# A change to a kernel

A Trainium2 kernel in raw Bass. Each change is traced through the code before it is run; then its result is given, and at the end why.

## The inputs

From the reference program:

~~~python
D_MODEL = 1024
BATCH = 1
SEQ = 256
DEPTH = 2
MEM_LEN = 256
EPS = 1e-6
MIX_WIDTH = D_MODEL
GROUP_WIDTH = MIX_WIDTH // 4
GLA_HEADS = 4
GLA_DV = GROUP_WIDTH // GLA_HEADS
GLA_DK = GLA_DV // 2
GLA_RANK = 16
GLA_TAU = 16.0
GLA_CHUNK = 64
POOL_WINDOWS = (2, 4, 8, 16)
POOL_GROUPS = len(POOL_WINDOWS)
POOL_CG = GROUP_WIDTH // POOL_GROUPS
DSA_HEADS = 4
DSA_DH = GROUP_WIDTH // DSA_HEADS
IDX_HEADS = 8
IDX_DIM = 32
DSA_TOPK_MAX = 256
DSA_QBLOCK = 128
SGU_GROUPS = 4
SGU_CHUNK = 128
SGU_CG = GROUP_WIDTH // SGU_GROUPS
REL_BUCKETS = 32
REL_MAX_DIST = 128
XA_HEADS = 4
XA_DH = 64
D_FF = 2816
N_EXPERTS = 8
TOP_K = 2
D_FF_EXPERT = 3584
IN_SPLITS = (
    GLA_HEADS * GLA_DK, GLA_HEADS * GLA_DK, GROUP_WIDTH, GROUP_WIDTH, GLA_RANK,
    GROUP_WIDTH,
    GROUP_WIDTH, GROUP_WIDTH, GROUP_WIDTH, IDX_HEADS * IDX_DIM, IDX_DIM, IDX_HEADS,
    2 * GROUP_WIDTH,
)
IN_WIDTH = sum(IN_SPLITS)
kernel_name = 'hybrid_parallel_group_block'
F32 = jnp.float32
~~~

The reference program's inputs, by name, type and shape:

~~~text
x: float32 [1, 256, 1024]
mem: float32 [1, 256, 1024]
rel_bias: float32 [32, 4]
final_norm: float32 [1024]
norm_mix: float32 [2, 1024]
w_in: float32 [2, 1024, 2616]
gla_wa2: float32 [2, 16, 128]
gla_ba: float32 [2, 128]
gla_norm: float32 [2, 256]
pool_w: float32 [2, 4, 64, 64]
pool_b: float32 [2, 4, 64]
pool_scale: float32 [2, 256]
sgu_ln_g: float32 [2, 256]
sgu_ln_b: float32 [2, 256]
sgu_w: float32 [2, 4, 128, 128]
sgu_b: float32 [2, 4, 128]
w_out: float32 [2, 1024, 1024]
norm_xa: float32 [2, 1024]
norm_mem: float32 [2, 1024]
xa_wq: float32 [2, 1024, 256]
xa_wkv: float32 [2, 1024, 512]
xa_wo: float32 [2, 256, 1024]
norm_ffn: float32 [2, 1024]
ffn_w1: float32 [1, 1024, 2816]
ffn_w3: float32 [1, 1024, 2816]
ffn_w2: float32 [1, 2816, 1024]
router: float32 [1, 1024, 8]
moe_w1: float32 [1, 8, 1024, 3584]
moe_w3: float32 [1, 8, 1024, 3584]
moe_w2: float32 [1, 8, 3584, 1024]
~~~

## The kernel

This version passes the check below. Parts that the changes do not touch are left out, as marked.

~~~python
import math
from contextlib import ExitStack
import numpy as np
import concourse.bass as bass
from concourse import mybir
P = 128
F32 = mybir.dt.float32
F32R = mybir.dt.float32r
I32 = mybir.dt.int32
U8 = mybir.dt.uint8
ALU = mybir.AluOpType
ACT = mybir.ActivationFunctionType
AX = mybir.AxisListType.X
SEQ, D, DEPTH, MEM = 256, 1024, 2, 256
TT = SEQ // P
KT = D // P
GW = 256
EPS = 1e-6
HEADS = 4
GLA_DK, GLA_DV, GLA_RANK, CHUNK = 32, 64, 16, 64
IDX_HEADS, IDX_DIM, TOPK = 8, 32, 64
DH = 64
WINDOWS = (2, 4, 8, 16)
PAD = 16
N_EXP, FE, FF = 8, 3584, 2816
BUCKETS, MAX_DIST = 32, 128
IN_W = 2616
RING = 7
LAYER_TURNS = 5
JOB_TURNS = 3
FC = 512
NCH = FE // FC
MAX_JOBS = N_EXP + 3
PIECE, NB = 1024, 4
QP = 4096 // PIECE
JOB_UNITS = [(1, 0), (3, 0)] + [x for c in range(1, NCH) for x in ((1, c), (3, c), (2, c - 1))] + [(2, NCH - 1)]
UNIT_OF = {x: u for u, x in enumerate(JOB_UNITS)}
JOB_PIECES = QP * len(JOB_UNITS)
def after(unit):
    return QP * UNIT_OF[unit] + QP - 1 + NB
FFN_TILES = (4, 3, 3, 3, 3, 3, 3)
NEG, MARK, HALF = -3.0e38, -3.4e38, -3.2e38
C_AQ, C_AV, C_AG, C_LR, C_BU = 0, 256, 512, 768, 784
C_CQ, C_CK, C_CV, C_QI, C_KI, C_WI, C_UV = 1040, 1296, 1552, 1808, 2064, 2096, 2104
IN_UNITS = ((C_QI, C_UV), (0, 512), (C_AG, C_BU), (C_CQ, C_CV), (C_CV, C_QI), (C_BU, C_CQ), (C_UV, IN_W))
U_QI, U_A, U_AG, U_CQ, U_CV, U_BU, U_UV = range(7)
U_WKV, U_WOUT, U_WQ, U_WO = 0, 1, 5, 6
WOUT_ORDER = (1, 0, 3, 2)
R_MIX, R_XA, R_MEM, R_FFN, R_BA, R_PB, R_PS, R_SB, N_ROWS = 0, 8, 16, 24, 32, 33, 35, 37, 41
CONST = {}
# ... lines 51 to 55 left out
CONST_W = _at
def shape_constants():
# ... lines 58 to 60 left out
    def put(name, v):
        c[:, CONST[name][0]:CONST[name][1]] = v
# ... lines 63 to 77 left out
    gla = np.ascontiguousarray(np.tile(gla[:, None, :], (1, HEADS, 1)).reshape(P, HEADS * P)).astype(np.float32)
# ... lines 79 to 87 left out
def build(nc, A, out):
    ctx = ExitStack()
    with ctx:
        def sb(name, shape, dt=F32):
            return ctx.enter_context(nc.sbuf_tensor(name, shape, dt))
        def sem(name):
            return ctx.enter_context(nc.semaphore(name))
        ring = sb("ring", [P, RING, 4096])
# ... lines 96 to 98 left out
        base = nc.sbuf_base
        xnT = sb("xnT", [P, KT, SEQ])
        mixT = xnT
        memT = sb("memT", [P, KT, MEM])
        qidx = sb("qidx", [P, 1024])
        qT = sb("qT", [P, 2, SEQ])
        kT = sb("kT", [P, 2, SEQ])
# ... lines 106 to 109 left out
        glab = sb("glab", [P, 512])
        kdec = sb("kdec", [P, 512])
        Sst = sb("Sst", [P, 3, GW])
        bu = sb("bu", [P, 2, PAD + SEQ])
        pw1 = sb("pw1", [P, 2, PAD + SEQ])
        stretch = nc.sbuf_base - base
        def over(name, shape):
            n = 4 * int(np.prod(shape[1:]))
            assert over.at + n <= stretch
            t = nc.alloc_sbuf_tensor_at(name, shape, F32R, offset=base + over.at, align_bytes=32)
            over.at += n
            return t
        over.at = 0
        w_hi, w_lo = over("w_hi", [P, NB, PIECE]), over("w_lo", [P, NB, PIECE])
        xg_hi, xg_lo = over("xg_hi", [P, KT, P]), over("xg_lo", [P, KT, P])
        at_hi, at_lo = over("at_hi", [P, 4, P]), over("at_lo", [P, 4, P])
        pw2 = sb("pw2", [P, 2, PAD + SEQ])
        uvg = sb("uvg", [P, TT, 512])
        bias = sb("bias", [P, HEADS, 256])
        r2 = sb("r2", [P, 2048])
        bc = sb("bc", [P, 3, GW])
        wsT = sb("wsT", [P, 4, P])
        pwbd = sb("pwbd", [P, 2, P])
        wa2 = sb("wa2", [GLA_RANK, P])
        prow = sb("prow", [N_ROWS, P])
        pcol = sb("pcol", [P, N_ROWS])
        routw = sb("routw", [P, KT, N_EXP])
        wis = sb("wis", [P, TT, IDX_HEADS])
        score = sb("score", [P, 2, 256])
        m8 = sb("m8", [P, 8])
        tick = sb("tick", [P, 2])
        zeros = sb("zeros", [P, GW])
        kxT = sb("kxT", [P, 2, MEM])
        vx = sb("vx", [P, 2, GW])
        st = sb("st", [P, 96])
        tabi = sb("tabi", [1, 16], I32)
        jobt = sb("jobt", [P, TT, 2, MAX_JOBS + 1])
        def cc(name, a=0, b=None):
            lo, hi = CONST[name]
            return cst[:, lo + a:hi if b is None else lo + b]
        ident = cc("ident")
        ps = [ctx.enter_context(nc.psum_tensor(f"bank{i}", [P, 512], F32)) for i in range(8)]
        def v3(t, a, b, x):
            return t[:, a:b].rearrange("p (x y) -> p x y", x=x)
        def xT(kt):
            return ps[kt // 2][:, 256 * (kt % 2):256 * (kt % 2) + 256]
# ... lines 156 to 172 left out
        osq = v3(kdec, 0, 512, 2)
        vn = uvg[:, :, 256:512]
        oxT = kT
        f_sil, f_act = v3(glab, 0, 512, 2), v3(kdec, 0, 512, 2)
        xnf = xnT[:, :, :].rearrange("p k m -> p (k m)")
        j_sil = [t[:, :, :].rearrange("p a b -> p (a b)") for t in (kxT, vx)]
        j_act = pw2[:, :, :].rearrange("p a b -> p (a b)")[:, 0:FC]
        yrow = uvg[:, :, :].rearrange("p a b -> p (a b)")
        hot, hotg, hotgT = (bc[:, i, :].rearrange("p (t s) -> p t s", t=2) for i in range(3))
        fnorm = bias[:, :, :].rearrange("p h x -> p (h x)")
# ... lines 183 to 188 left out
        names = """loaded_h loaded_mem loaded_const loaded_par loaded_fnorm bias_rows bias_hank stored v_chain a_chain
            g_chain bias_ps hank_ps bias_done h_upd ss_ready ms_ready rstd_ready xr_ready xT_ps xT_v xT_a
            par_free zeroed wkv_scaled pcol_ps pcol_done wsm_done ws_ps ws_done la_ready ls_ready b_ready
            eb_ready qe_ready r2_zero qbd_done kd_ready att_ps att_done kd_ps kdr_done kv_ps s_ready o_ps osq
            ms_gla r_gla og_done pool_out vms vr vn_done sg_ps od_done pt1_ps pt0_ps pt1_v pt1_a pt0_v pv_ps
            oc_done mt_ps mt_v mt_a xpv_ps ox_done xo_ps xo_done f_h f_s f_a  rlog_ps top_diff top_exp
            sel_ready rank_ps jobs_ready j_h1 j_h3 j_s j_a j_tps j_th j_t j_yps j_yv j_ya j_g j_gps j_gtps j_gh j_gl
            j_gt j_c1 j_cv loaded_nffn hi_ready lo_ready piece_free fin_ms fin_r fin scored dots_ps rel lg p xmx xp xpt_ps xpt_a lg_ps xlg_ps xpt_v""".split()
        S = {n: sem(n) for n in names}
        arrived = [sem(f"arrived{i}") for i in range(RING)]
        slot_free = [sem(f"slot_free{i}") for i in range(RING)]
        GROUPS = ("qi", "ki", "a", "av", "lr", "ag", "logit", "q", "k", "cv", "bu", "uv0", "uv1", "kx", "vx", "y", "xq", "wout", "xout")
        ENDS = {"ki": (U_QI, 0), "av": (U_A, 0), "ag": (U_AG, 0), "k": (U_CQ, 0), "cv": (U_CV, 0), "bu": (U_BU, 0),
# ... lines 202 to 205 left out
        rev = nc.dram_tensor("bias_scratch", (HEADS, 384), F32, kind="Internal")
        block = ctx.enter_context(nc.Block())
        def chain(eng, s):
            n = [0]
            def link(ins):
                n[0] += 1
                ins.then_inc(s, 1)
                eng.wait_ge(s, n[0])
            def restart():
                n[0] = 0
                eng.sem_clear(s)
            return link, restart
        def rows(ap, n):
            return ap.rearrange("(r c) -> r c", c=P)
        @block.sync
        def _(sp):
            sp.dma_start(xr, A["mem"][0].rearrange("(t p) d -> p t d", p=P)).then_inc(S["loaded_mem"], 16)
            sp.dma_start(h[:, :, :], A["x"][0].rearrange("(t p) d -> p t d", p=P)).then_inc(S["loaded_h"], 16)
            sp.dma_start(cst[:, :], consts).then_inc(S["loaded_const"], 16)
            sp.dma_start(uvg[:, 1, :], glam).then_inc(S["loaded_const"], 16)
            sp.dma_start(routw[:, :, :], A["router"][0].rearrange("(k p) e -> p k e", p=P)).then_inc(S["loaded_const"], 16)
            sp.dma_start(gla[0:BUCKETS, 0:384], onehot).then_inc(S["loaded_const"], 16)
            sp.dma_start(kdec[0:BUCKETS, 0:HEADS], A["rel_bias"]).then_inc(S["loaded_const"], 16)
            sp.dma_start(glab[:, 0:P], flip).then_inc(S["loaded_const"], 16)
            with sp.Fori(0, DEPTH) as layer:
                lay = bass.ds(layer, 1)
# ... lines 232 to 251 left out
                def unit(t, s, dst, src):
                    sp.wait_ge(slot_free[s], 1)
                    sp.wait_ge(slot_free[s], turn[t])
                    sp.dma_start(dst, src).then_inc(arrived[s], 16)
# ... lines 256 to 278 left out
            def job_loads(j, e):
                turns = [sp.snap(j * JOB_TURNS + (2 * LAYER_TURNS - 3 + t + 1)) for t in range(JOB_TURNS)]
                ex = bass.ds(e, 1)
                for u, (w, c) in enumerate(JOB_UNITS):
                    slot = ring[:, u % RING, :]
                    sp.wait_ge(slot_free[u % RING], 1)
                    sp.wait_ge(slot_free[u % RING], turns[u // RING])
                    if w == 2:
                        dst, src = v3(slot, 0, 4096, 4), A["moe_w2"][0, ex, FC * c:FC * c + FC, :]
                    else:
                        dst, src = v3(slot, 0, 4096, KT), A[f"moe_w{w}"][0, ex, :, FC * c:FC * c + FC]
                    sp.dma_start(dst, src.rearrange("e (k p) c -> p (e k) c", p=P)).then_inc(arrived[u % RING], 16)
# ... lines 291 to 306 left out
        def _(gp):
            link, restart = chain(gp, S["g_chain"])
            def take_wait():
                link(gp.tensor_tensor(tick[:, 0:1], tick[:, 1:2], tick[:, 1:2], ALU.add))
            link(gp.memset(tick[:, :], 0.0))
            gp.memset(zeros[:, :], 0.0).then_inc(S["zeroed"], 1)
            link(gp.memset(bu[:, :, 0:PAD], 0.0))
            link(gp.memset(pw1[:, :, 0:PAD], 0.0))
            link(gp.memset(pw2[:, :, 0:PAD], 0.0))
            gp.memset(pwbd[:, :, :], 0.0).then_inc(S["par_free"], 1)
            gp.wait_ge(S["zeroed"], 1)
            gp.wait_ge(S["loaded_const"], 96)
            link(gp.tensor_copy(gmask[:, :], uvg[:, 1, :]))
            with gp.Fori(0, DEPTH) as layer:
                L1 = gp.snap(layer + 1)
                first, second = gp.snap(layer * 2 + 1), gp.snap(layer * 2 + 2)
                landed1 = gp.snap(layer * (16 * LAYER_TURNS) + 32)
                restart()
                gp.wait_ge(S["scored"], second)
                take_wait()
                gp.memset(r2[:, :], 0.0).then_inc(S["r2_zero"], 1)
                gp.wait_ge(S["pcol_done"], L1)
                gp.wait_ge(arrived[U_WKV], landed1)
                take_wait()
                for k in range(KT):
                    w = ring[:, U_WKV, 512 * k:512 * k + 512]
                    i = gp.tensor_scalar(w, w, pcol[:, R_MEM + k:R_MEM + k + 1], None, ALU.mult)
                i.then_inc(S["wkv_scaled"], 1)
                gp.wait_ge(g_ev["bu"], L1)
                t1 = slice(PAD, PAD + SEQ)
                def shifted(k):
                    return slice(PAD - k, PAD + SEQ - k)
                inv = v3(cc("inv"), 0, 512, 2)
                def mean_less_self(src, p0, m):
                    link(gp.tensor_tensor(src[p0:p0 + 64, m, t1], src[p0:p0 + 64, m, t1], inv[p0:p0 + 64, m, :],
                                          ALU.mult))
                    return gp.tensor_tensor(bu[p0:p0 + 64, m, t1], src[p0:p0 + 64, m, t1], bu[p0:p0 + 64, m, t1],
                                            ALU.subtract)
                link(gp.tensor_tensor(pw1[:, :, t1], bu[:, :, t1], bu[:, :, shifted(1)], ALU.add))
                link(gp.tensor_tensor(pw2[:, :, t1], pw1[:, :, t1], pw1[:, :, shifted(2)], ALU.add))
                link(mean_less_self(pw1, 0, 0))
                link(mean_less_self(pw2, 64, 0))
                link(gp.tensor_tensor(pw1[:, 1, t1], pw2[:, 1, t1], pw2[:, 1, shifted(4)], ALU.add))
                link(gp.tensor_tensor(pw2[:, 1, t1], pw1[:, 1, t1], pw1[:, 1, shifted(8)], ALU.add))
                link(mean_less_self(pw1, 0, 1))
                mean_less_self(pw2, 64, 1).then_inc(S["pool_out"], 1)
                gp.wait_ge(S["pool_out"], L1)
        @block.scalar
        def _(act):
            link, restart = chain(act, S["a_chain"])
            def norm(src, junk, n, g0):
                link(act.activation(junk, src[:, 0, :], ACT.Square, accum_out=ss[:, 0:1]))
                act.activation(junk, src[:, 1, :], ACT.Square, accum_out=ss[:, 1:2]).then_inc(S["ss_ready"], 1)
                act.wait_ge(S["ms_ready"], n)
                act.activation(rs, ms, ACT.Sqrt).then_inc(S["rstd_ready"], 1)
                act.wait_ge(S["xT_ps"], n)
                dst = memT if g0 is None else xnT
                for kt in range(KT // 2, KT):
                    i = act.activation(dst[:, kt, :], xT(kt), ACT.Copy,
                                       scale=1.0 if g0 is None else pcol[:, g0 + kt:g0 + kt + 1])
                i.then_inc(S["xT_a"], 1)
# ... lines 368 to 379 left out
            with act.Fori(0, DEPTH) as layer:
# ... lines 381 to 383 left out
                def group(name):
                    act.wait_ge(g_ps[name], ended[ENDS[name][1]] if name in ENDS else L1)
# ... lines 386 to 388 left out
                def out_of(name, dst, src, func=ACT.Copy):
                    group(name)
                    act.activation(dst, src, func).then_inc(g_ev[name], 1)
# ... lines 392 to 465 left out
                for t in range(TT):
                    act.wait_ge(S["xpt_ps"], second if t else first)
                    act.activation(pT_x[t][:, 4:8, :], v3(ps[5 + 2 * t], 0, 512, 4), ACT.Copy)\
                       .then_inc(S["xpt_a"], 1)
                act.wait_ge(S["h_upd"], hv[2])
                norm(h, r2[:, 0:1024], nv[2], R_FFN)
                with act.If(layer < 1):
                    for f in range(FF // P):
                        act.wait_ge(S["f_h"], f + 1)
                        act.activation(f_sil[:, f % 2, :], ps[f % 2][:, 0:256], ACT.Silu).then_inc(S["f_s"], 1)
            act.wait_ge(S["top_diff"], 1)
            act.activation(s_e, s_d, ACT.Exp).then_inc(S["top_exp"], 1)
            act.wait_ge(S["jobs_ready"], 1)
            n_jobs = act.value_load(tabi[0:1, 0:1], min_val=N_EXP, max_val=MAX_JOBS)
            def gather_hi(n):
                act.wait_ge(S["j_gps"], n)
                for b in range(2):
                    i = act.activation(xg_hi[:, 4 * b:4 * b + 4, :], v3(ps[2 + b], 0, 512, 4), ACT.Copy)
                i.then_inc(S["j_gh"], 1)
            def yrow_out(n):
                act.wait_ge(S["j_yps"], n)
                act.activation(yrow[:, 512:1024], ps[7][:, :], ACT.Copy).then_inc(S["j_ya"], 1)
            def transposed(n):
                act.wait_ge(S["j_tps"], n)
                act.activation(at_hi[:, :, :], v3(ps[4], 0, 512, 4), ACT.Copy).then_inc(S["j_th"], 1)
            gather_hi(1)
            with act.Fori(0, n_jobs) as j:
                cn = [act.snap(j * NCH + (c + 1)) for c in range(NCH)]
                j1, j2, pieces = act.snap(j + 1), act.snap(j + 2), act.snap(j * JOB_PIECES)
                landed = [act.snap(j * (16 * JOB_TURNS) + 16 * (2 * LAYER_TURNS - 3 + t + 1)) for t in range(JOB_TURNS)]
                for i in range(JOB_PIECES):
                    if i == NB - 1:
                        yrow_out(j1)
                    for c in range(NCH):
                        if i == after((1, c)):
                            act.wait_ge(S["j_h1"], cn[c])
                            act.activation(j_sil[c % 2], ps[2 * (c % 2)][:, :], ACT.Silu).then_inc(S["j_s"], 1)
                        if c < NCH - 1 and i == after((1, c + 1)) + 1:
                            transposed(cn[c])
# ... lines 505 to 517 left out
        def _(dve):
            link, restart = chain(dve, S["v_chain"])
            mult, add, sub, amax, amin = ALU.mult, ALU.add, ALU.subtract, ALU.max, ALU.min
            def inverse_mean(dst, src, n):
                link(dve.tensor_scalar(dst, src, 1.0 / n, EPS, mult, add))
                return dve.reciprocal(dst, dst)
            def norm(src, n, g0):
                dve.wait_ge(S["ss_ready"], n)
                inverse_mean(ms, ss, D).then_inc(S["ms_ready"], 1)
                dve.wait_ge(S["rstd_ready"], n)
                for t in range(TT):
                    i = dve.tensor_scalar(xr[:, t, :], src[:, t, :], rs[:, t:t + 1], None, mult)
                i.then_inc(S["xr_ready"], 1)
                dve.wait_ge(S["xT_ps"], n)
                dst = memT if g0 is None else xnT
                for kt in range(KT // 2):
                    i = dve.tensor_scalar(dst[:, kt, :], xT(kt),
                                          1.0 if g0 is None else pcol[:, g0 + kt:g0 + kt + 1], None, mult)
                i.then_inc(S["xT_v"], 1)
            def add_rows(banks):
                for k, b in enumerate(banks):
                    dst = h[:, k // 2, 512 * (k % 2):512 * (k % 2) + 512]
                    i = dve.tensor_tensor(dst, dst, ps[b][:, :], add)
                return i
# ... lines 542 to 545 left out
            with dve.Fori(0, DEPTH) as layer:
# ... lines 547 to 549 left out
                def group(name):
                    dve.wait_ge(g_ps[name], ended[ENDS[name][1]] if name in ENDS else L1)
# ... lines 552 to 554 left out
                def out_of(name, dst, src):
                    group(name)
                    dve.tensor_copy(dst, src).then_inc(g_ev[name], 1)
# ... lines 558 to 677 left out
                dve.tensor_copy(mixT[:, 4:6, :], v3(ps[5], 0, 512, 2)).then_inc(S["mt_v"], 1)
# ... lines 679 to 695 left out
                for t in range(TT):
                    i = dve.tensor_tensor(v3(oc[:, t, :], 0, 256, 4), v3(ps[2 * t], 0, 256, 4),
                                          s_rec[:, 4 * t:4 * t + 4].unsqueeze(2).broadcast_to([P, 4, DH]), mult)
                i.then_inc(S["ox_done"], 1)
                dve.wait_ge(S["xo_ps"], L1)
                dve.tensor_copy(oxT[:, :, :], v3(ps[1], 0, 512, 2)).then_inc(S["xo_done"], 1)
                group("xout")
                add_rows((4, 5, 6, 7)).then_inc(S["h_upd"], 1)
                dve.wait_ge(S["h_upd"], nv[1])
                norm(h, nv[2], R_FFN)
                with dve.If(layer < 1):
                    for f in range(FF // P):
                        dve.wait_ge(S["f_s"], f + 1)
                        dve.tensor_tensor(f_act[:, f % 2, :], f_sil[:, f % 2, :], ps[f % 2][:, 256:512], mult)\
                           .then_inc(S["f_a"], 1)
                    dve.wait_ge(slot_free[RING - 1], LAYER_TURNS + 1)
                    add_rows((4, 5, 6, 7)).then_inc(S["h_upd"], 1)
                    dve.wait_ge(S["h_upd"], 4)
            restart()
            scf = score[:, :, :].rearrange("p a b -> p (a b)")
            def r3(i):
                return v3(scf, 16 * i, 16 * i + 16, 2)
            lg, eq, k1, lg2, k2, sel, gate, pos, tmp = (r3(i) for i in range(9))
            best = [scf[:, 160 + 2 * i:162 + 2 * i] for i in range(4)]
            def rep(v):
                return v.unsqueeze(2).broadcast_to([P, TT, N_EXP])
            def per_tile(v):
                return v.unsqueeze(1).broadcast_to([P, TT, N_EXP])
            dve.wait_ge(S["rlog_ps"], 1)
            link(dve.tensor_copy(lg, v3(ps[4], 0, 16, 2)))
            def first_best(src, top, first, hot1):
                link(dve.tensor_reduce(top, src, AX, amax))
                link(dve.tensor_tensor(eq, src, rep(top), ALU.is_equal))
                link(dve.tensor_tensor(eq, eq, per_tile(cc("erev")), mult))
                link(dve.tensor_reduce(first, eq, AX, amax))
                link(dve.tensor_tensor(hot1, eq, rep(first), ALU.is_equal))
# ... lines 732 to 734 left out
            dve.tensor_tensor(s_d, best[2], best[0], sub).then_inc(S["top_diff"], 1)
# ... lines 736 to 768 left out
            def slots_of(dst, j, gated):
                for t in range(TT):
                    i = dve.tensor_scalar(dst[:, t, :], cc("iota"), jobt[:, t, 0, bass.ds(j, 1)],
                                          jobt[:, t, 1, bass.ds(j, 1)] if gated else None,
                                          ALU.is_equal, mult if gated else ALU.bypass)
                return i
            def gather_lo(n):
                dve.wait_ge(S["j_gh"], n)
                for b in range(2):
                    i = dve.tensor_tensor(xg_lo[:, 4 * b:4 * b + 4, :], v3(ps[2 + b], 0, 512, 4),
                                          xg_hi[:, 4 * b:4 * b + 4, :], sub)
                i.then_inc(S["j_gl"], 1)
            def yrow_out(n):
                dve.wait_ge(S["j_yps"], n)
                dve.tensor_copy(yrow[:, 0:512], ps[6][:, :]).then_inc(S["j_yv"], 1)
            def transposed(n):
                dve.wait_ge(S["j_th"], n)
                dve.tensor_tensor(at_lo[:, :, :], v3(ps[4], 0, 512, 4), at_hi[:, :, :], sub).then_inc(S["j_t"], 1)
            def combined(n):
                dve.wait_ge(S["j_c1"], n)
                add_rows((4, 5, 6, 7)).then_inc(S["j_cv"], 1)
            dve.wait_ge(S["loaded_nffn"], 16)
            for t in range(TT):
                dve.tensor_tensor(xr[:, t, :], xr[:, t, :], yrow, mult)
            slots_of(hot, 0, False).then_inc(S["j_g"], 1)
            dve.memset(hotgT, 0.0).then_inc(S["j_gt"], 1)
            gather_lo(1)
            with dve.Fori(0, n_jobs) as j:
                cn = [dve.snap(j * NCH + (c + 1)) for c in range(NCH)]
                j1, j2, pieces = dve.snap(j + 1), dve.snap(j + 2), dve.snap(j * JOB_PIECES)
                for i in range(JOB_PIECES):
                    if i == NB - 1:
                        yrow_out(j1)
                    for c in range(NCH):
                        if i == after((3, c)):
                            dve.wait_ge(S["j_s"], cn[c])
                            dve.wait_ge(S["j_h3"], cn[c])
                            dve.tensor_tensor(j_act, j_sil[c % 2], ps[2 * (c % 2) + 1][:, :], mult).then_inc(S["j_a"], 1)
                        if c < NCH - 1 and i == after((1, c + 1)) + 1:
                            transposed(cn[c])
# ... lines 809 to 836 left out
        def _(pe):
            mm = pe.matmul
            def transposes(n):
                pe.wait_ge(S["xr_ready"], n)
                for kt in range(KT):
                    for t in range(TT):
                        c0 = 256 * (kt % 2) + P * t
                        i = pe.transpose(ps[kt // 2][:, c0:c0 + P], xr[:, t, P * kt:P * kt + P], ident)
                i.then_inc(S["xT_ps"], 1)
                pe.wait_ge(S["xT_v"], n)
                pe.wait_ge(S["xT_a"], n)
            def on_features(dst, w, src=xnT):
                for k in range(KT):
                    i = mm(dst, w[:, k, :], src[:, k, :], start=k == 0, stop=k == KT - 1)
                return i
            def on_tokens(dst, w, t, src=xnT):
                for k in range(KT):
                    i = mm(dst, src[:, k, P * t:P * t + P], w[:, k, :], start=k == 0, stop=k == KT - 1)
                return i
            pe.wait_ge(S["loaded_const"], 96)
            for s in range(RING):
                pe.sem_inc(slot_free[s], 1)
            transposes(1)
            mm(ps[4][0:HEADS, 0:384], kdec[0:BUCKETS, 0:HEADS], gla[0:BUCKETS, 0:384], start=True, stop=True)\
                .then_inc(S["bias_ps"], 1)
            pe.wait_ge(S["bias_hank"], 16)
# ... lines 863 to 866 left out
            with pe.Fori(0, DEPTH) as layer:
# ... lines 868 to 872 left out
                def w_in(u):
                    lo, hi = IN_UNITS[u]
                    return v3(ring[:, u, :], 0, KT * (hi - lo), KT)
# ... lines 876 to 892 left out
                def dots(t, n):
                    for hh in range(IDX_HEADS):
                        r0 = 32 * (hh % 4)
                        c0 = 256 * (hh // 4)
                        i = mm(ps[hh % 4][:, c0:c0 + n], qiT[r0:r0 + 32, hh // 4, P * t:P * t + P],
                               kiT[r0:r0 + 32, 0:n], start=True, stop=True, tile_position=(r0, 0))
                    return i
# ... lines 900 to 996 left out
                def attend(t, n, keys, banks, name):
                    for hh in range(HEADS):
                        r0 = 64 * (hh % 2)
                        c0 = n * (hh // 2)
                        i = mm(ps[banks + hh % 2][:, c0:c0 + n], qT[r0:r0 + 64, hh // 2, P * t:P * t + P],
                               keys[r0:r0 + 64, hh // 2, 0:n], start=True, stop=True)
                    i.then_inc(S[name], 1)
                def values(dst, pT, vals, t, tiles):
                    for hh in range(HEADS):
                        for k in range(tiles):
                            i = mm(dst[:, 64 * hh:64 * hh + 64], pT[:, tiles * hh + k, :],
                                   vals[:, k, 64 * hh:64 * hh + 64], start=k == 0, stop=k == tiles - 1)
                    return i
# ... lines 1010 to 1028 left out
                def transpose_rows(bank, src):
                    for k in range(2):
                        for t in range(TT):
                            c0 = 256 * k + P * t
                            i = pe.transpose(ps[bank][:, c0:c0 + P], src[:, t, P * k:P * k + P], ident)
                    return i
# ... lines 1035 to 1078 left out
                transpose_rows(1, oc).then_inc(S["xo_ps"], 1)
                pe.wait_ge(S["xo_done"], L1)
                pe.wait_ge(arrived[U_WO], landed[1])
                w = v3(ring[:, U_WO, :], 0, 2048, 2)
                for t in range(TT):
# ... lines 1084 to 1087 left out
                i.then_inc(g_ps["xout"], 1)
                transposes(nv[2])
                with pe.If(layer < 1):
                    def down(f, slot, k, frees):
                        pe.wait_ge(S["f_a"], f + 1)
                        w2 = ring[:, slot, k * D:k * D + D]
                        for q in range(4):
                            i = mm(ps[4 + q][:, :], f_act[:, f % 2, P * (q // 2):P * (q // 2) + P],
                                   w2[:, 512 * (q % 2):512 * (q % 2) + 512], start=f == 0, stop=f == FF // P - 1)
                            if q < len(frees):
                                i.then_inc(slot_free[frees[q]], 1)
                        return i
                    f = 0
                    before = None
                    for c, n in enumerate(FFN_TILES):
                        u1, u3, u2 = 3 * c, 3 * c + 1, 3 * c + 2
                        for k in range(n):
                            for w, u in enumerate((u1, u3)):
                                if k == 0:
                                    pe.wait_ge(arrived[u % RING], landed[2 + u // RING])
                                wt = v3(ring[:, u % RING, :], 0, KT * n * P, KT)
                                i = on_features(ps[f % 2][:, 256 * w:256 * w + 256], wt[:, :, P * k:P * k + P])
                            i.then_inc(S["f_h"], 1)
                            frees = (u1 % RING, u3 % RING) if k == n - 1 else ()
                            if before is not None:
                                bf, bslot, bk, blast = before
                                i = down(bf, bslot, bk, frees)
                                if blast:
                                    i.then_inc(slot_free[bslot], 1)
                            if k == 0:
                                pe.wait_ge(arrived[u2 % RING], landed[2 + u2 // RING])
                            before = (f, u2 % RING, k, k == n - 1)
                            f += 1
                    down(before[0], before[1], before[2], ()).then_inc(slot_free[before[1]], 1)
            for t in range(TT):
                i = on_tokens(ps[4][:, 8 * t:8 * t + 8], routw, t)
            i.then_inc(S["rlog_ps"], 1)
            pe.wait_ge(S["sel_ready"], 1)
            sel = score[:, :, :].rearrange("p a b -> p (a b)")[:, 80:96]
# ... lines 1127 to 1130 left out
            mm(ps[5][:, 16:24], ones, sel[:, 0:8], start=True, stop=False)
            mm(ps[5][:, 16:24], ones, sel[:, 8:16], start=False, stop=True).then_inc(S["rank_ps"], 1)
            pe.wait_ge(S["jobs_ready"], 1)
            n_jobs = pe.value_load(tabi[0:1, 0:1], min_val=N_EXP, max_val=MAX_JOBS)
            def gather(n):
                pe.wait_ge(S["j_g"], n)
                for kt in range(KT):
                    for t in range(TT):
                        i = mm(ps[2 + kt // 4][:, P * (kt % 4):P * (kt % 4) + P], xr[:, t, P * kt:P * kt + P],
                               hot[:, t, :], start=t == 0, stop=t == TT - 1)
                i.then_inc(S["j_gps"], 1)
# ... lines 1142 to 1146 left out
            def combine(n):
                pe.wait_ge(S["j_gt"], n)
                for half, ready in ((0, "j_yv"), (1, "j_ya")):
                    pe.wait_ge(S[ready], n)
                    for t in range(TT):
                        i = mm(ps[4 + 2 * t + half][:, :], hotgT[:, t, :], yrow[:, 512 * half:512 * half + 512],
                               start=True, stop=True)
                i.then_inc(S["j_c1"], 1)
            for _ in range(NB - 1):
                pe.sem_inc(S["piece_free"], 1)
            with pe.Fori(0, n_jobs) as j:
                cn = [pe.snap(j * NCH + (c + 1)) for c in range(NCH)]
                j1, j2, pieces = pe.snap(j + 1), pe.snap(j + 2), pe.snap(j * JOB_PIECES)
                def products(w, c):
                    u = UNIT_OF[w, c]
                    for q in range(QP):
                        i = QP * u + q
                        pe.wait_ge(S["lo_ready"], pieces + (i + 1))
                        hi, lo = w_hi[:, i % NB, :], w_lo[:, i % NB, :]
                        steps = []
                        for part in range(2):
                            if w == 2:
                                dst, xh, xl = ps[6 + part], at_hi[:, q, :], at_lo[:, q, :]
                                opens, closes = c == 0 and q == 0, c == NCH - 1 and q == QP - 1
                            else:
                                k = 2 * q + part
                                dst, xh, xl = ps[2 * (c % 2) + (w == 3)], xg_hi[:, k, :], xg_lo[:, k, :]
                                opens, closes = k == 0, k == KT - 1
                            wh, wl = hi[:, FC * part:FC * part + FC], lo[:, FC * part:FC * part + FC]
                            steps += [(dst, xh, wh, opens, False), (dst, xl, wh, False, False), (dst, xh, wl, False, closes)]
                        for n, (dst, x, y, opens, closes) in enumerate(steps):
                            ins = mm(dst[:, :], x, y, start=opens, stop=closes)
                            if n == 0:
                                ins.then_inc(S["piece_free"], 1)
                            elif n == 1 and q == QP - 1:
                                ins.then_inc(slot_free[u % RING], 1)
                    return ins
                def transpose_act(c):
                    pe.wait_ge(S["j_a"], cn[c])
                    for f in range(4):
                        i = pe.transpose(ps[4][:, P * f:P * f + P], j_act[:, P * f:P * f + P], ident)
                    i.then_inc(S["j_tps"], 1)
                pe.wait_ge(S["j_gl"], j1)
                products(1, 0).then_inc(S["j_h1"], 1)
                products(3, 0).then_inc(S["j_h3"], 1)
# ... lines 1192 to 1208 left out
INPUTS = ("x", "mem", "rel_bias", "final_norm", "norm_mix", "w_in", "gla_wa2", "gla_ba", "gla_norm", "pool_w", "pool_b",
          "pool_scale", "sgu_ln_g", "sgu_ln_b", "sgu_w", "sgu_b", "w_out", "norm_xa", "norm_mem", "xa_wq", "xa_wkv",
          "xa_wo", "norm_ffn", "ffn_w1", "ffn_w3", "ffn_w2", "router", "moe_w1", "moe_w3", "moe_w2")
def kernel(**inputs):
# ... lines 1213 to 1220 left out
    aps = {name: nc.dram_tensor(f"in_{name}", a.shape, _mybir.dt.from_np(a.dtype), kind="ExternalInput").ap()
           for name, a in arrays.items()}
    out = nc.dram_tensor("out", arrays["x"].shape, _mybir.dt.from_np(arrays["x"].dtype), kind="ExternalOutput").ap()
# ... lines 1224 to 1227 left out
~~~

## The check

Each version is built for the chip and then run in the instruction-level simulator with its race detector on. The run must end, and the outputs must be finite and agree with the reference within bounds. A version can fail by a data race, a semaphore race, a deadlock, NaN or inf, wrong values, a read of memory that it has not written, or a refusal by the build. The simulator fills memory that was never written with NaN and refuses most reads of bytes that still belong to an earlier tile.

## Change 1, to the kernel above

~~~diff
--- before.py
+++ after.py
@@ -36,9 +36,11 @@
 JOB_UNITS = [(1, 0), (3, 0)] + [x for c in range(1, NCH) for x in ((1, c), (3, c), (2, c - 1))] + [(2, NCH - 1)]
 UNIT_OF = {x: u for u, x in enumerate(JOB_UNITS)}
 JOB_PIECES = QP * len(JOB_UNITS)
+FFN_TILES = (4, 3, 3, 3, 3, 3, 3)
+FFN_PIECES = [x for f in range(FF // P) for x in ((1, f), (3, f), (2, f - 1)) if x[1] >= 0] + [(2, FF // P - 1)]
+FFN_WHERE = [(c, k, n) for c, n in enumerate(FFN_TILES) for k in range(n)]
 def after(unit):
     return QP * UNIT_OF[unit] + QP - 1 + NB
-FFN_TILES = (4, 3, 3, 3, 3, 3, 3)
 NEG, MARK, HALF = -3.0e38, -3.4e38, -3.2e38
 C_AQ, C_AV, C_AG, C_LR, C_BU = 0, 256, 512, 768, 784
 C_CQ, C_CK, C_CV, C_QI, C_KI, C_WI, C_UV = 1040, 1296, 1552, 1808, 2064, 2096, 2104
@@ -99,7 +101,6 @@
         base = nc.sbuf_base
         xnT = sb("xnT", [P, KT, SEQ])
         mixT = xnT
-        memT = sb("memT", [P, KT, MEM])
         qidx = sb("qidx", [P, 1024])
         qT = sb("qT", [P, 2, SEQ])
         kT = sb("kT", [P, 2, SEQ])
@@ -110,22 +111,30 @@
         glab = sb("glab", [P, 512])
         kdec = sb("kdec", [P, 512])
         Sst = sb("Sst", [P, 3, GW])
+        kxT = sb("kxT", [P, 2, MEM])
+        vx = sb("vx", [P, 2, GW])
         bu = sb("bu", [P, 2, PAD + SEQ])
         pw1 = sb("pw1", [P, 2, PAD + SEQ])
+        pw2 = sb("pw2", [P, 2, PAD + SEQ])
+        to_mem = nc.sbuf_base - base
+        memT = sb("memT", [P, KT, MEM])
         stretch = nc.sbuf_base - base
         def over(name, shape):
             n = 4 * int(np.prod(shape[1:]))
-            assert over.at + n <= stretch
+            assert over.at + n <= over.end
             t = nc.alloc_sbuf_tensor_at(name, shape, F32R, offset=base + over.at, align_bytes=32)
             over.at += n
             return t
-        over.at = 0
+        over.at, over.end = 0, stretch
         w_hi, w_lo = over("w_hi", [P, NB, PIECE]), over("w_lo", [P, NB, PIECE])
         xg_hi, xg_lo = over("xg_hi", [P, KT, P]), over("xg_lo", [P, KT, P])
         at_hi, at_lo = over("at_hi", [P, 4, P]), over("at_lo", [P, 4, P])
-        pw2 = sb("pw2", [P, 2, PAD + SEQ])
+        assert over.at <= stretch - 4096
+        over.at, over.end = 8 * NB * PIECE, to_mem
+        x_lo, fa_hi = over("x_lo", [P, KT, SEQ]), over("fa_hi", [P, 2, SEQ])
         uvg = sb("uvg", [P, TT, 512])
         bias = sb("bias", [P, HEADS, 256])
+        r2_at = nc.sbuf_base
         r2 = sb("r2", [P, 2048])
         bc = sb("bc", [P, 3, GW])
         wsT = sb("wsT", [P, 4, P])
@@ -135,15 +144,16 @@
         pcol = sb("pcol", [P, N_ROWS])
         routw = sb("routw", [P, KT, N_EXP])
         wis = sb("wis", [P, TT, IDX_HEADS])
+        score_at = nc.sbuf_base
         score = sb("score", [P, 2, 256])
         m8 = sb("m8", [P, 8])
         tick = sb("tick", [P, 2])
         zeros = sb("zeros", [P, GW])
-        kxT = sb("kxT", [P, 2, MEM])
-        vx = sb("vx", [P, 2, GW])
         st = sb("st", [P, 96])
         tabi = sb("tabi", [1, 16], I32)
         jobt = sb("jobt", [P, TT, 2, MAX_JOBS + 1])
+        x_hi = nc.alloc_sbuf_tensor_at("x_hi", [P, KT, SEQ], F32R, offset=r2_at, align_bytes=32)
+        fa_lo = nc.alloc_sbuf_tensor_at("fa_lo", [P, 2, SEQ], F32R, offset=score_at, align_bytes=32)
         def cc(name, a=0, b=None):
             lo, hi = CONST[name]
             return cst[:, lo + a:hi if b is None else lo + b]
@@ -173,10 +183,10 @@
         osq = v3(kdec, 0, 512, 2)
         vn = uvg[:, :, 256:512]
         oxT = kT
-        f_sil, f_act = v3(glab, 0, 512, 2), v3(kdec, 0, 512, 2)
+        f_sil = v3(uvg[:, 1, :], 0, 512, 2)
         xnf = xnT[:, :, :].rearrange("p k m -> p (k m)")
-        j_sil = [t[:, :, :].rearrange("p a b -> p (a b)") for t in (kxT, vx)]
-        j_act = pw2[:, :, :].rearrange("p a b -> p (a b)")[:, 0:FC]
+        j_sil = [memT[:, 4 + 2 * i:6 + 2 * i, :].rearrange("p a b -> p (a b)") for i in range(2)]
+        j_act = wsT[:, :, :].rearrange("p a b -> p (a b)")
         yrow = uvg[:, :, :].rearrange("p a b -> p (a b)")
         hot, hotg, hotgT = (bc[:, i, :].rearrange("p (t s) -> p t s", t=2) for i in range(3))
         fnorm = bias[:, :, :].rearrange("p h x -> p (h x)")
@@ -191,7 +201,7 @@
             par_free zeroed wkv_scaled pcol_ps pcol_done wsm_done ws_ps ws_done la_ready ls_ready b_ready
             eb_ready qe_ready r2_zero qbd_done kd_ready att_ps att_done kd_ps kdr_done kv_ps s_ready o_ps osq
             ms_gla r_gla og_done pool_out vms vr vn_done sg_ps od_done pt1_ps pt0_ps pt1_v pt1_a pt0_v pv_ps
-            oc_done mt_ps mt_v mt_a xpv_ps ox_done xo_ps xo_done f_h f_s f_a  rlog_ps top_diff top_exp
+            oc_done mt_ps mt_v mt_a xpv_ps ox_done xo_ps xo_done f_y f_x f_xh f_h f_s f_a  rlog_ps top_diff top_exp
             sel_ready rank_ps jobs_ready j_h1 j_h3 j_s j_a j_tps j_th j_t j_yps j_yv j_ya j_g j_gps j_gtps j_gh j_gl
             j_gt j_c1 j_cv loaded_nffn hi_ready lo_ready piece_free fin_ms fin_r fin scored dots_ps rel lg p xmx xp xpt_ps xpt_a lg_ps xlg_ps xpt_v""".split()
         S = {n: sem(n) for n in names}
@@ -217,6 +227,15 @@
             return link, restart
         def rows(ap, n):
             return ap.rearrange("(r c) -> r c", c=P)
+        def ffn_piece(i):
+            w, f = FFN_PIECES[i]
+            c, k, n = FFN_WHERE[f]
+            u = 3 * c + (0, 2, 1)[w - 1]
+            slot = ring[:, u % RING, :]
+            weights = slot[:, k * D:k * D + D] if w == 2 else v3(slot, 0, KT * n * P, KT)[:, :, P * k:P * k + P]
+            return u, k == 0, k == n - 1, weights
+        def as_piece(w, buf):
+            return buf if w == 2 else v3(buf, 0, PIECE, KT)
         @block.sync
         def _(sp):
             sp.dma_start(xr, A["mem"][0].rearrange("(t p) d -> p t d", p=P)).then_inc(S["loaded_mem"], 16)
@@ -310,9 +329,6 @@
                 link(gp.tensor_tensor(tick[:, 0:1], tick[:, 1:2], tick[:, 1:2], ALU.add))
             link(gp.memset(tick[:, :], 0.0))
             gp.memset(zeros[:, :], 0.0).then_inc(S["zeroed"], 1)
-            link(gp.memset(bu[:, :, 0:PAD], 0.0))
-            link(gp.memset(pw1[:, :, 0:PAD], 0.0))
-            link(gp.memset(pw2[:, :, 0:PAD], 0.0))
             gp.memset(pwbd[:, :, :], 0.0).then_inc(S["par_free"], 1)
             gp.wait_ge(S["zeroed"], 1)
             gp.wait_ge(S["loaded_const"], 96)
@@ -325,6 +341,8 @@
                 gp.wait_ge(S["scored"], second)
                 take_wait()
                 gp.memset(r2[:, :], 0.0).then_inc(S["r2_zero"], 1)
+                for t in (bu, pw1, pw2):
+                    link(gp.memset(t[:, :, 0:PAD], 0.0))
                 gp.wait_ge(S["pcol_done"], L1)
                 gp.wait_ge(arrived[U_WKV], landed1)
                 take_wait()
@@ -470,9 +488,18 @@
                 act.wait_ge(S["h_upd"], hv[2])
                 norm(h, r2[:, 0:1024], nv[2], R_FFN)
                 with act.If(layer < 1):
-                    for f in range(FF // P):
-                        act.wait_ge(S["f_h"], f + 1)
-                        act.activation(f_sil[:, f % 2, :], ps[f % 2][:, 0:256], ACT.Silu).then_inc(S["f_s"], 1)
+                    act.activation(x_hi[:, :, :], xnT[:, :, :], ACT.Copy).then_inc(S["f_xh"], 1)
+                    act.wait_ge(S["f_x"], 1)
+                    for i, (w, _) in enumerate(FFN_PIECES):
+                        if i >= NB and FFN_PIECES[i - NB][0] == 3:
+                            f = FFN_PIECES[i - NB][1]
+                            act.wait_ge(S["f_h"], f + 1)
+                            act.activation(f_sil[:, f % 2, :], ps[f % 2][:, 0:256], ACT.Silu).then_inc(S["f_s"], 1)
+                        u, begins, _, weights = ffn_piece(i)
+                        if begins:
+                            act.wait_ge(arrived[u % RING], 16 * (3 + u // RING))
+                        act.wait_ge(S["piece_free"], i + 1)
+                        act.activation(as_piece(w, w_hi[:, i % NB, :]), weights, ACT.Copy).then_inc(S["hi_ready"], 1)
             act.wait_ge(S["top_diff"], 1)
             act.activation(s_e, s_d, ACT.Exp).then_inc(S["top_exp"], 1)
             act.wait_ge(S["jobs_ready"], 1)
@@ -491,7 +518,7 @@
             gather_hi(1)
             with act.Fori(0, n_jobs) as j:
                 cn = [act.snap(j * NCH + (c + 1)) for c in range(NCH)]
-                j1, j2, pieces = act.snap(j + 1), act.snap(j + 2), act.snap(j * JOB_PIECES)
+                j1, j2, pieces = act.snap(j + 1), act.snap(j + 2), act.snap(j * JOB_PIECES + len(FFN_PIECES))
                 landed = [act.snap(j * (16 * JOB_TURNS) + 16 * (2 * LAYER_TURNS - 3 + t + 1)) for t in range(JOB_TURNS)]
                 for i in range(JOB_PIECES):
                     if i == NB - 1:
@@ -704,11 +731,21 @@
                 dve.wait_ge(S["h_upd"], nv[1])
                 norm(h, nv[2], R_FFN)
                 with dve.If(layer < 1):
-                    for f in range(FF // P):
-                        dve.wait_ge(S["f_s"], f + 1)
-                        dve.tensor_tensor(f_act[:, f % 2, :], f_sil[:, f % 2, :], ps[f % 2][:, 256:512], mult)\
-                           .then_inc(S["f_a"], 1)
-                    dve.wait_ge(slot_free[RING - 1], LAYER_TURNS + 1)
+                    dve.wait_ge(S["f_xh"], 1)
+                    dve.tensor_tensor(x_lo[:, :, :], xnT[:, :, :], x_hi[:, :, :], sub).then_inc(S["f_x"], 1)
+                    for i, (w, _) in enumerate(FFN_PIECES):
+                        if i >= NB and FFN_PIECES[i - NB][0] == 3:
+                            f = FFN_PIECES[i - NB][1]
+                            dve.wait_ge(S["f_s"], f + 1)
+                            link(dve.tensor_tensor(f_sil[:, f % 2, :], f_sil[:, f % 2, :], ps[f % 2][:, 256:512], mult))
+                            link(dve.tensor_copy(fa_hi[:, f % 2, :], f_sil[:, f % 2, :]))
+                            dve.tensor_tensor(fa_lo[:, f % 2, :], f_sil[:, f % 2, :], fa_hi[:, f % 2, :], sub)\
+                               .then_inc(S["f_a"], 1)
+                        _, _, _, weights = ffn_piece(i)
+                        dve.wait_ge(S["hi_ready"], i + 1)
+                        dve.tensor_tensor(as_piece(w, w_lo[:, i % NB, :]), weights, as_piece(w, w_hi[:, i % NB, :]), sub)\
+                           .then_inc(S["lo_ready"], 1)
+                    dve.wait_ge(S["f_y"], 1)
                     add_rows((4, 5, 6, 7)).then_inc(S["h_upd"], 1)
                     dve.wait_ge(S["h_upd"], 4)
             restart()
@@ -795,7 +832,7 @@
             gather_lo(1)
             with dve.Fori(0, n_jobs) as j:
                 cn = [dve.snap(j * NCH + (c + 1)) for c in range(NCH)]
-                j1, j2, pieces = dve.snap(j + 1), dve.snap(j + 2), dve.snap(j * JOB_PIECES)
+                j1, j2, pieces = dve.snap(j + 1), dve.snap(j + 2), dve.snap(j * JOB_PIECES + len(FFN_PIECES))
                 for i in range(JOB_PIECES):
                     if i == NB - 1:
                         yrow_out(j1)
@@ -856,6 +893,19 @@
             pe.wait_ge(S["loaded_const"], 96)
             for s in range(RING):
                 pe.sem_inc(slot_free[s], 1)
+            for _ in range(NB - 1):
+                pe.sem_inc(S["piece_free"], 1)
+            def split_products(i, steps, ends):
+                n = 0
+                for dst, xh, xl, wh, wl, opens, closes in steps:
+                    for x, y in ((xh, wh), (xl, wh), (xh, wl)):
+                        ins = mm(dst, x, y, start=opens and n % 3 == 0, stop=closes and n % 3 == 2)
+                        if n == 0:
+                            ins.then_inc(S["piece_free"], 1)
+                        elif n == 1 and ends is not None:
+                            ins.then_inc(slot_free[ends], 1)
+                        n += 1
+                return ins
             transposes(1)
             mm(ps[4][0:HEADS, 0:384], kdec[0:BUCKETS, 0:HEADS], gla[0:BUCKETS, 0:384], start=True, stop=True)\
                 .then_inc(S["bias_ps"], 1)
@@ -1088,37 +1138,27 @@
                 i.then_inc(g_ps["xout"], 1)
                 transposes(nv[2])
                 with pe.If(layer < 1):
-                    def down(f, slot, k, frees):
-                        pe.wait_ge(S["f_a"], f + 1)
-                        w2 = ring[:, slot, k * D:k * D + D]
-                        for q in range(4):
-                            i = mm(ps[4 + q][:, :], f_act[:, f % 2, P * (q // 2):P * (q // 2) + P],
-                                   w2[:, 512 * (q % 2):512 * (q % 2) + 512], start=f == 0, stop=f == FF // P - 1)
-                            if q < len(frees):
-                                i.then_inc(slot_free[frees[q]], 1)
-                        return i
-                    f = 0
-                    before = None
-                    for c, n in enumerate(FFN_TILES):
-                        u1, u3, u2 = 3 * c, 3 * c + 1, 3 * c + 2
-                        for k in range(n):
-                            for w, u in enumerate((u1, u3)):
-                                if k == 0:
-                                    pe.wait_ge(arrived[u % RING], landed[2 + u // RING])
-                                wt = v3(ring[:, u % RING, :], 0, KT * n * P, KT)
-                                i = on_features(ps[f % 2][:, 256 * w:256 * w + 256], wt[:, :, P * k:P * k + P])
-                            i.then_inc(S["f_h"], 1)
-                            frees = (u1 % RING, u3 % RING) if k == n - 1 else ()
-                            if before is not None:
-                                bf, bslot, bk, blast = before
-                                i = down(bf, bslot, bk, frees)
-                                if blast:
-                                    i.then_inc(slot_free[bslot], 1)
-                            if k == 0:
-                                pe.wait_ge(arrived[u2 % RING], landed[2 + u2 // RING])
-                            before = (f, u2 % RING, k, k == n - 1)
-                            f += 1
-                    down(before[0], before[1], before[2], ()).then_inc(slot_free[before[1]], 1)
+                    for i, (w, f) in enumerate(FFN_PIECES):
+                        u, _, ends, _ = ffn_piece(i)
+                        if w == 2:
+                            pe.wait_ge(S["f_a"], f + 1)
+                        pe.wait_ge(S["lo_ready"], i + 1)
+                        wh, wl = as_piece(w, w_hi[:, i % NB, :]), as_piece(w, w_lo[:, i % NB, :])
+                        steps = []
+                        if w == 2:
+                            for q in range(4):
+                                tok, col = slice(P * (q // 2), P * (q // 2) + P), slice(512 * (q % 2), 512 * (q % 2) + 512)
+                                steps.append((ps[4 + q][:, :], fa_hi[:, f % 2, tok], fa_lo[:, f % 2, tok],
+                                              wh[:, col], wl[:, col], f == 0, f == FF // P - 1))
+                        else:
+                            dst = ps[f % 2][:, 0:256] if w == 1 else ps[f % 2][:, 256:512]
+                            for k in range(KT):
+                                steps.append((dst, wh[:, k, :], wl[:, k, :], x_hi[:, k, :], x_lo[:, k, :],
+                                              k == 0, k == KT - 1))
+                        ins = split_products(i, steps, u % RING if ends else None)
+                        if w == 3:
+                            ins.then_inc(S["f_h"], 1)
+                    ins.then_inc(S["f_y"], 1)
             for t in range(TT):
                 i = on_tokens(ps[4][:, 8 * t:8 * t + 8], routw, t)
             i.then_inc(S["rlog_ps"], 1)
@@ -1152,11 +1192,9 @@
                         i = mm(ps[4 + 2 * t + half][:, :], hotgT[:, t, :], yrow[:, 512 * half:512 * half + 512],
                                start=True, stop=True)
                 i.then_inc(S["j_c1"], 1)
-            for _ in range(NB - 1):
-                pe.sem_inc(S["piece_free"], 1)
             with pe.Fori(0, n_jobs) as j:
                 cn = [pe.snap(j * NCH + (c + 1)) for c in range(NCH)]
-                j1, j2, pieces = pe.snap(j + 1), pe.snap(j + 2), pe.snap(j * JOB_PIECES)
+                j1, j2, pieces = pe.snap(j + 1), pe.snap(j + 2), pe.snap(j * JOB_PIECES + len(FFN_PIECES))
                 def products(w, c):
                     u = UNIT_OF[w, c]
                     for q in range(QP):
@@ -1172,14 +1210,9 @@
                                 k = 2 * q + part
                                 dst, xh, xl = ps[2 * (c % 2) + (w == 3)], xg_hi[:, k, :], xg_lo[:, k, :]
                                 opens, closes = k == 0, k == KT - 1
-                            wh, wl = hi[:, FC * part:FC * part + FC], lo[:, FC * part:FC * part + FC]
-                            steps += [(dst, xh, wh, opens, False), (dst, xl, wh, False, False), (dst, xh, wl, False, closes)]
-                        for n, (dst, x, y, opens, closes) in enumerate(steps):
-                            ins = mm(dst[:, :], x, y, start=opens, stop=closes)
-                            if n == 0:
-                                ins.then_inc(S["piece_free"], 1)
-                            elif n == 1 and q == QP - 1:
-                                ins.then_inc(slot_free[u % RING], 1)
+                            cols = slice(FC * part, FC * part + FC)
+                            steps.append((dst[:, :], xh, xl, hi[:, cols], lo[:, cols], opens, closes))
+                        ins = split_products(i, steps, u % RING if q == QP - 1 else None)
                     return ins
                 def transpose_act(c):
                     pe.wait_ge(S["j_a"], cn[c])
~~~

### Trace

1. The diff in order.
- Constants: `FFN_TILES` moves; `FFN_PIECES` and `FFN_WHERE` are new.
- SBUF: `memT` moves after `pw2`. `kxT`, `vx` and `pw2` move into the overlaid stretch. `over` gains an end. `x_lo` and `fa_hi` lie over the stretch from byte 32768, `x_hi` over `r2`, `fa_lo` over `score`.
- Views: `f_sil` goes to `uvg[:, 1, :]`, `j_sil` to `memT[:, 4:8]`, `j_act` to `wsT`.
- Semaphores: `f_y`, `f_x` and `f_xh` are new. Helpers `ffn_piece` and `as_piece` are new.
- gpsimd: pad memsets move into the layer loop.
- scalar, vector, tensor: the FFN becomes a hi/lo piece pipeline on `hi_ready`, `lo_ready` and `piece_free`. The job loops' `pieces` starts at `len(FFN_PIECES)`. `split_products` replaces the inline matmul list, and the initial `piece_free` increments move to kernel start.

2. Space. `w_hi` and `w_lo` take 32768 bytes, `x_lo` 8192 and `fa_hi` 2048, ending at 43008, which must not exceed `to_mem`. The printed part of the new stretch up to `pw2` is 8192+4096+2048+2048 (xnT, qidx, qT, kT), +2048+2048+3072 (glab, kdec, Sst), +2048+2048 (kxT, vx), +3·2176 = 34176. Lines 106 to 109 are left out. The old assert bounds them: 45056 <= 36096 + unseen, so unseen >= 8960 and `to_mem` >= 43136. The assert holds with at least 128 bytes spare. With `memT`, the stretch is at least 51328, so `over.at <= stretch - 4096` reads 45056 <= 47232. `x_hi` is exactly `r2` (8192 bytes) and `fa_lo` exactly `score` (2048). No overflow.

3. Does the overlay destroy `memT` between the layers? FFN buffers end at 43008, below `to_mem`, so it survives to layer 1. During the jobs, `at_lo` may reach into its front, while `j_sil` uses its last 4096 bytes, which the assert keeps clear. Closed. The pads of `bu`, `pw1` and `pw2` are destroyed in layer 0 and rewritten each layer by `for t in (bu, pw1, pw2)`, before gpsimd's shifted reads.

4. `x_hi` is a new read of `xnT`; who orders it? On scalar, `norm(h, r2[:, 0:1024], nv[2], R_FFN)` ends with
`act.wait_ge(S["xT_ps"], n)`, four activations writing `xnT[:, 4:8]`, and `i.then_inc(S["xT_a"], 1)`.
The next instruction in the `If` is `act.activation(x_hi[:, :, :], xnT[:, :, :], ACT.Copy)`, with no wait in front of it.
It reads all eight kt planes. Planes 0 to 3 are written by vector in its own `norm`, after vector's own `dve.wait_ge(S["xT_ps"], n)`, signalled by `i.then_inc(S["xT_v"], 1)`.

5. Is there an indirect path from `xT_v` to scalar? Scalar's last wait is on `xT_ps`, which tensor raises after the transposes. Vector's four writes begin only once that same semaphore is raised, so the wait cannot cover them. Waits on `xT_v` sit on tensor, in `transposes`: `pe.wait_ge(S["xT_v"], n)`. In the old code scalar's first FFN wait was `f_h`, raised by tensor matmuls issued after those waits, so the edge existed then. The new copy runs ahead of any tensor signal. The bootstrap skill page says unsynced concurrent access to the same memory is a real hazard and that engines order only through semaphores. So vector's write and scalar's read of `xnT[:, 0:4]` are unordered on every schedule. Planes 4 to 7 were written by scalar itself with no wait on `xT_a` either; the Trainium skill (VectorE page) reports stale same-engine reads, including a ScalarE accumulator output read as the next op's scale. That is a second doubt at the same line.

6. The following step on vector is `dve.wait_ge(S["f_xh"], 1)` then `x_lo = xnT - x_hi`. Scalar's planes are covered if `f_xh` completes after them; vector's own planes have no own wait on `xT_v`. The later overwrite of `xnT` by `w_hi` waits on `f_x` (`act.wait_ge(S["f_x"], 1)`), and `w_lo` follows through `hi_ready`; those are ordered.

7. Piece indices. For f=0 the list has (1,0),(3,0) at 0 and 1. For f>=1, (1,f) is 3f-1, (3,f) is 3f and (2,f-1) is 3f+1; the closing (2,21) is 65. Length 66.
`piece_free` starts at 3 and gains one per piece at its first matmul. Scalar's piece 4 waits for 5, met by piece 1's first matmul, after piece 0 finished with buffer 0, since TensorE matmuls complete in program order. Piece 65 waits for 66, met by piece 62. Ring buffers close.

8. Activations. Silu for f runs at loop index idx(3,f)+4. f=0: i=5, while tensor waits at piece 4 for `f_a` >= 1; scalar's `f_h` comes from piece 1, so progress holds. Middle, f=10: (3,10)=30, i=34, which is piece (2,10) itself; `f_h` 11 comes from piece 30, already fed. Last, f=20: 60, i=64, in range.
For f=21: (3,21)=63, needing i=67, but `enumerate(FFN_PIECES)` stops at 65. So neither engine ever makes `f_s` or `f_a` reach 22. Tensor at piece 65 executes `pe.wait_ge(S["f_a"], 22)` with the count at 21. Vector stands at `dve.wait_ge(S["f_y"], 1)`, raised by that piece. Scalar moves on and cannot help. That is a certain hang, unless the run stops earlier.

9. Remaining places. `arrived` waits: u=0 needs 48, u=20 needs 16·5=80, the third to fifth turns of layer 0. `slot_free` is raised on the second matmul of a unit's last piece, after `lo_ready` proves both readers of the ring slot done, once per unit. `f_h` and `f_y` land on matmuls 23 and 11, distinct from numbers 0 and 1.
Bank f%2: piece (1,f+2)=3f+5 comes after (2,f)=3f+4, which waited `f_a`, so Silu and the product read it first. The two halves of one bank are sequential groups, so the second start's clear harms no open group.
Job loops: `pieces` offset by 66 matches on the three engines shown.

10. Two faults stand. The unordered read of `xnT` by the `x_hi` copy is met at the FFN's first instruction in layer 0. The missing last activation hangs the FFN at its 66th piece, later in the same run. Both are present on every schedule; the race comes first, and the race detector is on. Forecast: a data race on `xnT`, with the hang behind it as the alternative.

Verdict before the run: it fails with a data race (chance of passing: 2 in 100).

### Result

The version failed with a data race.

~~~text
RaceCondition: Single-core race (core 0)
READ(xnT) without proper synchronization with prior op WRITE(xnT) which is DVE instruction #173, but this READ is only synchronized with DVE instructions through #172.
Prior Instruction I-1867 : DVE TensorScalarPtr wait:S[xT_ps]>=R[DVE_tmp_1857] out=[dt.float32@xnT_set:[[2048, 128], [1, 256]]] in=[dt.float32@bank0_set:[[512, 128], [1, 256]], dt.float32@pcol_set+24:[[41, 128], [1, 1]]] op0=AluOpType.mult reverse0=False op1=AluOpType.bypass reverse1=False apply_transpose=False is_tensor_scalar_addr=False is_scalar_tensor_tensor=False is_tensor_tensor_scan=False negate_second_output=False 
Current Instruction I-861 : ACT Activation out=[dt.float32r@x_hi_57_set:[[2048, 128], [1, 2048]]] in=[dt.float32@xnT_set:[[2048, 128], [1, 2048]], 0, 1, 0] func=ActivationFunctionType.Copy  update:S[f_xh]++1
~~~

## Trying a fix

Steps 4 and 5 found it: I-861, the `x_hi` copy, knows DVE only through #172, while #173, I-1867, writes `xnT`. Waits on `xT_v` and `xT_a` before that copy cover all eight planes. Step 8's missing product for f=21 also needs its tail.

~~~diff
--- before.py
+++ after.py
@@ -489,4 +489,6 @@
                 norm(h, r2[:, 0:1024], nv[2], R_FFN)
                 with act.If(layer < 1):
+                    act.wait_ge(S["xT_v"], nv[2])
+                    act.wait_ge(S["xT_a"], nv[2])
                     act.activation(x_hi[:, :, :], xnT[:, :, :], ACT.Copy).then_inc(S["f_xh"], 1)
                     act.wait_ge(S["f_x"], 1)
@@ -501,4 +503,7 @@
                         act.wait_ge(S["piece_free"], i + 1)
                         act.activation(as_piece(w, w_hi[:, i % NB, :]), weights, ACT.Copy).then_inc(S["hi_ready"], 1)
+                    f = FF // P - 1
+                    act.wait_ge(S["f_h"], f + 1)
+                    act.activation(f_sil[:, f % 2, :], ps[f % 2][:, 0:256], ACT.Silu).then_inc(S["f_s"], 1)
             act.wait_ge(S["top_diff"], 1)
             act.activation(s_e, s_d, ACT.Exp).then_inc(S["top_exp"], 1)
@@ -746,4 +751,10 @@
                         dve.tensor_tensor(as_piece(w, w_lo[:, i % NB, :]), weights, as_piece(w, w_hi[:, i % NB, :]), sub)\
                            .then_inc(S["lo_ready"], 1)
+                    f = FF // P - 1
+                    dve.wait_ge(S["f_s"], f + 1)
+                    link(dve.tensor_tensor(f_sil[:, f % 2, :], f_sil[:, f % 2, :], ps[f % 2][:, 256:512], mult))
+                    link(dve.tensor_copy(fa_hi[:, f % 2, :], f_sil[:, f % 2, :]))
+                    dve.tensor_tensor(fa_lo[:, f % 2, :], f_sil[:, f % 2, :], fa_hi[:, f % 2, :], sub)\
+                       .then_inc(S["f_a"], 1)
                     dve.wait_ge(S["f_y"], 1)
                     add_rows((4, 5, 6, 7)).then_inc(S["h_upd"], 1)
~~~

Both halves of `xnT` are complete before the copy, and `f_xh` carries that order to the `x_lo` subtraction. The tails raise `f_s` and `f_a` to 22, so piece 65 can run and raise `f_y`. No new bytes are used. The remaining risk is an overlay or chain restart whose ordering rests on left-out lines; a pass is more likely than not. Chance of passing: 72 in 100.

The patched version passed the check.

The run confirms the two waits and the two tails together; none was tested alone, so the run does not show by itself that `xT_a` or the tail for f=21 is needed, and the patched version was not run on a chip. The patch cures the fault and keeps the whole change.

## Why change 1 failed

Engines synchronize only through semaphores, by the Trainium skill ("Trainium Architecture — The Big Picture"). By the message, scalar's read of `xnT` is synchronized with DVE only through #172, and the write I-1867 itself waits on `xT_ps`; a wait on the event that releases a write does not cover that write.

A chip could take stale planes into `x_hi`; `x_lo`, computed as the difference, would absorb much of the error, at lost precision (not run).

The trace in hindsight. The forecast of the trace was right, by the right cause: steps 4 and 5 decided it. One false citation: step 5 says "The bootstrap skill page"; the sentence stands in "Trainium Architecture — The Big Picture". Step 2 used a bound on left-out lines, taken from the old assert; the build got through, which agrees.

The second fault, the missing trip for f=21 in step 8, holds by the code but was not run, as the race stopped the run first. The patched version does not have it. Step 6's doubt about vector's own planes is met there without a wait of vector's own: `f_xh` is now raised after scalar has waited on `xT_v`, so vector's wait on `f_xh` covers them.

To carry over. When a change adds or moves a read, check it against every engine, the reader's own included, that writes a part of what it reads: a wait on the event that lets those writes start does not cover them. When work is delayed by a fixed number of loop trips, check that the last items still have a trip, or a tail after the loop.
